# A change to a kernel

A Trainium2 kernel in Tile. Each change is traced through the code before it is run; then its result is given, and at the end why.

## The inputs

From the reference program:

~~~python
D_MODEL = 1024
BATCH = 1
SEQ = 512
DEPTH = 2
N_A = DEPTH // 2
N_B = DEPTH - N_A
CONV_WIDTH = 31
N_HEADS = 8
HEAD_DIM = 64
V_DIM = 2 * HEAD_DIM
QK_WIDTH = 2 * N_HEADS * HEAD_DIM
V_WIDTH = N_HEADS * V_DIM
N_BUCKETS = 32
MAX_DISTANCE = 128
Q_BLOCK = 128
N_EXPERTS = 16
N_GROUPS = 4
EXPERTS_PER_GROUP = N_EXPERTS // N_GROUPS
TOP_K = 2
D_EXPERT = 512
ALPHA = (2.0 * DEPTH) ** 0.25
BETA = (8.0 * DEPTH) ** -0.25
LN_EPS = 1e-5
kernel_name = "yoco_conformer_diffattn_grouped_moe"
_drawn_inputs = setup_inputs
def setup_inputs(seed: int = 0) -> dict:
    key = jax.random.key(seed)
    ks = jax.random.split(key, 32)
    nrm = jax.random.normal
    D, f32 = D_MODEL, jnp.float32
    w_kv_k = nrm(ks[9], (D, QK_WIDTH), f32) * D ** -0.5
    w_kv_v = nrm(ks[10], (D, V_WIDTH), f32) * D ** -0.5 * BETA
    return {
        "x": nrm(ks[0], (BATCH, SEQ, D), f32),
        "a_w_pw1": nrm(ks[1], (N_A, D, 2 * D), f32) * D ** -0.5,
        "a_b_pw1": 0.02 * nrm(ks[2], (N_A, 2 * D), f32),
        "a_w_dw": nrm(ks[3], (N_A, CONV_WIDTH, D), f32) * CONV_WIDTH ** -0.5,
        "a_b_dw": 0.02 * nrm(ks[4], (N_A, D), f32),
        "a_ln_g": 1.0 + 0.02 * nrm(ks[5], (N_A, D), f32),
        "a_ln_b": 0.02 * nrm(ks[6], (N_A, D), f32),
        "a_w_pw2": nrm(ks[7], (N_A, D, D), f32) * D ** -0.5 * BETA,
        "a_b_pw2": 0.02 * nrm(ks[8], (N_A, D), f32),
        "w_kv": jnp.concatenate([w_kv_k, w_kv_v], axis=1),
        "b_w_q": nrm(ks[11], (N_B, D, QK_WIDTH), f32) * D ** -0.5,
        "b_lambda": 0.1 * nrm(ks[12], (N_B, 4, HEAD_DIM), f32),
        "b_subln_g": 1.0 + 0.02 * nrm(ks[13], (N_B, V_DIM), f32),
        "b_w_o": nrm(ks[14], (N_B, V_WIDTH, D), f32) * V_WIDTH ** -0.5 * BETA,
        "rel_bias": 0.5 * nrm(ks[15], (N_BUCKETS, N_HEADS), f32),
        "ln_mix_g": 1.0 + 0.02 * nrm(ks[16], (DEPTH, D), f32),
        "ln_mix_b": 0.02 * nrm(ks[17], (DEPTH, D), f32),
        "ln_ffn_g": 1.0 + 0.02 * nrm(ks[18], (DEPTH, D), f32),
        "ln_ffn_b": 0.02 * nrm(ks[19], (DEPTH, D), f32),
        "router_w": nrm(ks[20], (D, N_EXPERTS), f32) * D ** -0.5,
        "router_bias": 0.01 * nrm(ks[21], (N_EXPERTS,), f32),
        "moe_w_gate": nrm(ks[22], (DEPTH, N_EXPERTS, D, D_EXPERT), f32) * D ** -0.5,
        "moe_w_up": nrm(ks[23], (DEPTH, N_EXPERTS, D, D_EXPERT), f32) * D ** -0.5,
        "moe_w_down": nrm(ks[24], (DEPTH, N_EXPERTS, D_EXPERT, D), f32) * D_EXPERT ** -0.5 * BETA,
    }
def setup_inputs(seed=0):
    import zlib
    import numpy as np
    out = dict(_drawn_inputs(seed))
    spreads = {}
    factors = {'a_b_pw1': 3.638, 'b_subln_g': 4.482}
    for name, (base, spread) in spreads.items():
        noise = np.random.default_rng([zlib.crc32(name.encode()), seed]).standard_normal(out[name].shape)
        drawn = base * np.exp(spread * noise) if base else spread * noise
        out[name] = __import__('jax').numpy.asarray(drawn.astype(out[name].dtype))
    for name, factor in factors.items():
        out[name] = (out[name] * factor).astype(out[name].dtype)
    return out
~~~

## The kernel

This version passes the check below. Parts that the changes do not touch are left out, as marked.

~~~python
import math
from contextlib import ExitStack
import numpy as np
import concourse.bass as bass
import concourse.tile as tile
from concourse import mybir
from concourse._compat import with_exitstack
F32 = mybir.dt.float32
F32R = mybir.dt.float32r
F16 = mybir.dt.float16
I32 = mybir.dt.int32
AF = mybir.ActivationFunctionType
ALU = mybir.AluOpType
AX = mybir.AxisListType
PSUM = bass.MemoryType.PSUM
DRAM = bass.MemoryType.DRAM
P = 128
D = 1024
T = 512
NT = T // P
KC = D // P
TAPS = 31
HEADS = 8
E = 16
NG = 4
F = 512
EPS = 1e-5
ALPHA = 4.0 ** 0.25
LAM0 = 0.8 - 0.6 * math.exp(-0.3 * 1)
BIG = 1.0e30
MAX_EXTRA = 7
RAW = 4
PE_CHUNKS = (5, 6, 7)
C_ID, C_TRI, C_IOTA, C_TID, C_REV, C_EXP, C_T16 = 0, 128, 256, 384, 388, 404, 420
C_W = 676
L_REL = 384
def shape_constants():
    c = np.zeros((P, C_W), np.float32)
    p = np.arange(P)
# ... lines 40 to 53 left out
    for i in range(L_REL):
        if rel[i] >= 0:
            oh[bucket[i], i] += 1
            oh[31, i] -= 1
        else:
            oh[32, i] = -BIG
    return c, oh
@with_exitstack
def trunk(ctx: ExitStack, tc, x, a_w_pw1, a_b_pw1, a_w_dw, a_b_dw, a_ln_g, a_ln_b, a_w_pw2, a_b_pw2,
          w_kv, b_w_q, b_lambda, b_subln_g, b_w_o, rel_bias,
          ln_mix_g, ln_mix_b, ln_ffn_g, ln_ffn_b,
          router_w, router_bias, moe_w_gate, moe_w_up, moe_w_down, cst, relhot, out):
    nc = tc.nc
    V, A, G, S, PE = nc.vector, nc.scalar, nc.gpsimd, nc.sync, nc.tensor
    uid = [0]
    def nm(s):
        uid[0] += 1
        return f"{s}_{uid[0]}"
    cp = ctx.enter_context(tc.tile_pool(name="cp", bufs=1))
    ring = ctx.enter_context(tc.tile_pool(name="ring", bufs=4))
    pst = ExitStack()
    psum = {}
    def psum_plan(**tags):
        pst.close()
        p = pst.enter_context(tc.tile_pool(name=nm("ps"), bufs=1, space=PSUM, reuse_waits="tile"))
        psum.clear()
        for t, n in tags.items():
            psum[t] = (p, n)
    dr = ctx.enter_context(tc.tile_pool(name="dr", bufs=1, space=DRAM))
    def pbank(tag, shape):
        p, n = psum[tag]
        return p.tile(shape, F32, tag=tag, name=nm(tag), bufs=n)
    def bank(shape):
        return pbank("mm", shape)
    def tbank(shape):
        return pbank("tp", shape)
    psum_plan(mm=6, tp=2)
    def piece(src, shape):
        raw = ring.tile(shape, F32, tag="raw", name=nm("raw"), bufs=RAW)
        if isinstance(src, (list, tuple)):
            for i, part in enumerate(src):
                S.dma_start(raw[:, i], part)
        else:
            S.dma_start(raw, src)
        hi = ring.tile(shape, F32R, tag="hi", name=nm("hi"))
        lo = ring.tile(shape, F32R, tag="lo", name=nm("lo"))
        A.activation(hi, raw, AF.Copy)
        V.tensor_tensor(lo, raw, hi.bitcast(F32), op=ALU.subtract)
        return hi, lo
    def split(hi, lo, src):
        A.activation(hi, src, AF.Copy)
        V.tensor_tensor(lo, src, hi.bitcast(F32), op=ALU.subtract)
    def dense_pieces(w, c0):
        v = w[:, c0:c0 + 512].rearrange("(h j p) c -> h p j c", h=2, p=P)
        return [piece(v[h], [P, 4, 512]) for h in range(2)]
    def mm3(acc, sh, sl, mh, ml, first, last):
        PE.matmul(acc, sh, mh, start=first, stop=False)
        PE.matmul(acc, sh, ml, start=False, stop=False)
        PE.matmul(acc, sl, mh, start=False, stop=last)
    xs = [dr.tile([T, D], F32, name=f"xs{i}") for i in range(3)]
    ys = [dr.tile([T, D], F32, name=f"ys{i}") for i in range(2)]
    brel = dr.tile([HEADS, P, L_REL], F32, name="brel")
    ident = cp.tile([P, P], F32, name="ident")
    A.dma_start(ident, cst[:, C_ID:C_ID + P])
    cs = cp.tile([P, C_W - P], F32, name="cs")
# ... lines 119 to 122 left out
    mhalf = cp.tile([P, 8], F32, name="mhalf")
    V.memset(mhalf, -0.5)
    ones = cp.tile([P, P], F32, name="ones")
    V.memset(ones, 1.0)
    ones16 = cp.tile([P, P], F16, name="ones16")
    V.memset(ones16, 1.0)
    tri16 = cp.tile([P, P], F16, name="tri16")
    V.tensor_copy(tri16, cs[:, C_TRI - P:C_TRI - P + P])
    iota1 = cp.tile([P, P], F16, name="iota1")
    V.tensor_copy(iota1, cs[:, C_IOTA - P:C_IOTA - P + P])
    tidp = cp.tile([P, NT], F16, name="tidp")
    V.tensor_scalar(tidp, tid, 1.0, None, op0=ALU.add)
    rw = cp.tile([P, KC, E], F32, name="rw")
    rb = cp.tile([P, E], F32, name="rb")
    def rstd_of(dst, var, n, scale=None):
        t = cp.tile([P, 8], F32, tag="rs_t", name=nm("rs_t"), bufs=4)
        if scale is None:
            V.tensor_scalar(t[:, :n], var, EPS, None, op0=ALU.add)
        else:
            V.tensor_scalar(t[:, :n], var, scale, EPS, op0=ALU.mult, op1=ALU.add)
        G.tensor_tensor(dst, t[:, :n], mhalf[:, :n], op=ALU.pow)
    def layer_norm(r, g_bc, b_bc):
        st = cp.tile([P, 2, 6], F32, tag="ln_st", name=nm("ln_st"), bufs=4)
        for h in range(2):
            V.bn_stats(st[:, h], r[:, h * 512:(h + 1) * 512])
        mv = cp.tile([P, 2], F32, tag="ln_mv", name=nm("ln_mv"), bufs=4)
        V.bn_aggr(mv, st)
        rs = cp.tile([P, 1], F32, tag="ln_rs", name=nm("ln_rs"), bufs=4)
        rstd_of(rs, mv[:, 1:2], 1)
        for h in range(2):
            c = slice(h * 512, (h + 1) * 512)
            V.scalar_tensor_tensor(r[:, c], r[:, c], mv[:, 0:1], g_bc[:, c], op0=ALU.subtract, op1=ALU.mult)
        for h in range(2):
            c = slice(h * 512, (h + 1) * 512)
            V.scalar_tensor_tensor(r[:, c], r[:, c], rs[:, 0:1], b_bc[:, c], op0=ALU.mult, op1=ALU.add)
    def vec_bc(pool, src, name):
        t = pool.tile([P, D], F32, name=nm(name), tag=name)
        S.dma_start(t, src[None, :].to_broadcast([P, D]))
        return t
    def transpose_tokens(dsts, src, strided):
        v = src.rearrange("t (p j) -> t j p", j=KC) if strided else src.rearrange("t (j p) -> t j p", p=P)
        for h in range(2):
            pt = tbank([P, 4, P])
            for j in range(4):
                PE.transpose(pt[:, j], v[:, 4 * h + j], ident)
            dsts(h, pt)
    def router_logits(lg, tb, xt, pool, bufs=2):
        rxT = pool.tile([P, KC, P], F32, tag="rxT", name=nm("rxT"), bufs=bufs)
        transpose_tokens(lambda h, pt: A.activation(rxT[:, 4 * h:4 * h + 4], pt, AF.Copy), xt, False)
        pl = tbank([P, E])
        for j in range(KC):
            PE.matmul(pl, rxT[:, j], rw[:, j], start=(j == 0), stop=(j == KC - 1))
        V.tensor_copy(lg[:, tb], pl)
    def t4(name, shape, dt=F32):
        return cp.tile(shape, dt, tag=name, name=nm(name))
    def route(lg):
        rev_b = rev[:, None, :].to_broadcast([P, NT, E])
        aff = t4("aff", [P, NT, E])
        A.activation(aff, lg, AF.Sigmoid)
        sel = t4("sel", [P, NT, E])
        V.tensor_tensor(sel, aff, rb[:, None, :].to_broadcast([P, NT, E]), op=ALU.add)
        s5 = sel.rearrange("p t (g a b) -> p (t g) a b", g=NG, a=2)
        mx = t4("gmx", [P, NT * NG, 2])
        mn = t4("gmn", [P, NT * NG, 2])
        V.tensor_tensor(mx, s5[:, :, :, 0], s5[:, :, :, 1], op=ALU.max)
        V.tensor_tensor(mn, s5[:, :, :, 0], s5[:, :, :, 1], op=ALU.min)
        q1 = t4("gq1", [P, NT * NG])
        q2 = t4("gq2", [P, NT * NG])
        q3 = t4("gq3", [P, NT * NG])
        V.tensor_tensor(q2, mx[:, :, 0], mx[:, :, 1], op=ALU.min)
        V.tensor_tensor(q3, mn[:, :, 0], mn[:, :, 1], op=ALU.max)
        V.tensor_tensor(q1, mx[:, :, 0], mx[:, :, 1], op=ALU.max)
        V.tensor_tensor(q2, q2, q3, op=ALU.max)
        V.tensor_tensor(q1, q1, q2, op=ALU.add)
        q1v = q1.rearrange("p (t g) -> p t g", g=NG)
        m1 = t4("gm1", [P, NT, 1])
        def first_hot(dst, key, revb, n, op):
            V.tensor_reduce(m1, key, axis=AX.X, op=ALU.max)
            V.tensor_tensor(dst, key, m1.to_broadcast([P, NT, n]), op=ALU.is_equal)
            V.tensor_tensor(dst, dst, revb, op=ALU.mult)
            V.tensor_reduce(m1, dst, axis=AX.X, op=ALU.max)
            V.tensor_tensor(dst, dst, m1.to_broadcast([P, NT, n]), op=op)
        gn = t4("gn", [P, NT, NG])
        first_hot(gn, q1v, rev[:, None, 0:NG].to_broadcast([P, NT, NG]), NG, ALU.not_equal)
        s4 = sel.rearrange("p t (g e) -> p t g e", g=NG)
        V.scalar_tensor_tensor(s4, gn[:, :, :, None].to_broadcast([P, NT, NG, 4]), -BIG, s4, op0=ALU.mult, op1=ALU.add)
        o1 = t4("o1", [P, NT, E])
        o2 = t4("o2", [P, NT, E])
        first_hot(o1, sel, rev_b, E, ALU.is_equal)
        V.scalar_tensor_tensor(sel, o1, -4.0 * BIG, sel, op0=ALU.mult, op1=ALU.add)
        first_hot(o2, sel, rev_b, E, ALU.is_equal)
        msk = t4("msk", [P, NT, E], F16)
        V.tensor_tensor(msk, o1, o2, op=ALU.add)
        pc = bank([P, NT + 1, E])
        PE.matmul(pc[:, 0:NT], tri16, msk, start=True, stop=False)
        for b in range(NT - 1):
            PE.matmul(pc[:, b + 1:NT], ones16, msk[:, b:b + 1].to_broadcast([P, NT - 1 - b, E]),
                      start=False, stop=(b == NT - 2))
        pos = t4("pos", [P, NT, E])
        V.scalar_tensor_tensor(pos, pc[:, 0:NT], 1.0, msk, op0=ALU.add, op1=ALU.mult)
        for b in range(NT):
            PE.matmul(pc[:, NT], ones16, msk[:, b], start=(b == 0), stop=(b == NT - 1))
        return dict(pos=pos, msk=msk, aff=aff, pc=pc, m1=m1, gt=o1)
    def route_gates(R):
        g, m1 = R["gt"], R["m1"]
        V.tensor_tensor(g, R["aff"], R["msk"], op=ALU.mult)
        V.tensor_reduce(m1, g, axis=AX.X, op=ALU.add)
        V.reciprocal(m1, m1)
        V.tensor_tensor(g, g, m1.to_broadcast([P, NT, E]), op=ALU.mult)
        gp = t4("gp", [P, NT, E, 3], F16)
        V.tensor_copy(gp[:, :, :, 0], g)
        for k in (1, 2):
            V.tensor_tensor(g, g, gp[:, :, :, k - 1], op=ALU.subtract)
            V.tensor_scalar(g, g, 4096.0, None, op0=ALU.mult)
            V.tensor_copy(gp[:, :, :, k], g)
        R["gp"] = gp
        cnt = t4("cnt", [P, E])
        V.tensor_copy(cnt, R["pc"][:, NT])
        nb = t4("nb", [P, E])
        nb2 = t4("nb2", [P, E])
        V.tensor_scalar(nb, cnt, float(P), None, op0=ALU.is_gt)
        for k in (2, 3):
            V.tensor_scalar(nb2, cnt, float(k * P), None, op0=ALU.is_gt)
            V.tensor_tensor(nb, nb, nb2, op=ALU.add)
        nx = t4("nx", [P, 1])
        V.tensor_reduce(nx, nb, axis=AX.X, op=ALU.add)
        nxi = t4("nxi", [P, 1], I32)
        V.tensor_copy(nxi, nx)
        R["nb"], R["nxi"] = nb, nxi
    def moe(l, R, xsrc, ydst):
        with ExitStack() as st:
            mp = st.enter_context(tc.tile_pool(name=f"moe{l}", bufs=2, reuse_waits="tile"))
            xg_bufs = [mp.tile([P, D], F32, name=f"xg{i}_{l}", tag=f"xg{i}", bufs=1) for i in range(3)]
            for t in xg_bufs:
                G.memset(t, 0.0)
            def onehot(pcol):
                oh = mp.tile([P, NT, P], F16, tag="oh", name=nm("oh"), bufs=3)
                V.tensor_tensor(oh, iota1[:, None, :].to_broadcast([P, NT, P]),
                                pcol.to_broadcast([P, NT, P]), op=ALU.is_equal)
                return oh
            def slot_rows(ips, n):
                pad = mp.tile([P, 4], F32, tag="pad", name=nm("pad"))
                V.tensor_scalar(pad[:, :n], ips, 0.0, 4096.0, op0=ALU.is_equal, op1=ALU.mult)
                ix = mp.tile([P, 4], I32, tag="ix", name=nm("ix"), bufs=8)
                V.scalar_tensor_tensor(ix[:, :n], ips, -1.0, pad[:, :n], op0=ALU.add, op1=ALU.add)
                return ix
            def slot_gates(gps, n):
                sg = mp.tile([P, 4], F32, tag="sgate", name=nm("sgate"), bufs=8)
                t = mp.tile([P, 4], F32, tag="sgt", name=nm("sgt"))
                V.tensor_scalar(t[:, :n], gps[:, :, 2], 2.0 ** -24, None, op0=ALU.mult)
                V.scalar_tensor_tensor(t[:, :n], gps[:, :, 1], 2.0 ** -12, t[:, :n], op0=ALU.mult, op1=ALU.add)
                V.tensor_tensor(sg[:, :n], t[:, :n], gps[:, :, 0], op=ALU.add)
                return sg
            def gather(ixcol, i):
                xg = xg_bufs[i % 3]
                G.indirect_dma_start(out=xg, out_offset=None, in_=xsrc[:, :],
                                     in_offset=bass.IndirectOffsetOnAxis(ap=ixcol, axis=0),
                                     bounds_check=T - 1, oob_is_err=False)
                return xg
            def transposed(xg):
                xh = mp.tile([P, KC, P], F32R, tag="xgh", name=nm("xgh"))
                xl = mp.tile([P, KC, P], F32R, tag="xgl", name=nm("xgl"))
                transpose_tokens(lambda h, pt: split(xh[:, 4 * h:4 * h + 4], xl[:, 4 * h:4 * h + 4], pt), xg, True)
                return xh, xl
            def halves_in(w):
                v = w.rearrange("(p j) f -> p j f", j=KC)
                return [piece(v[:, 4 * h:4 * h + 4], [P, 4, F]) for h in range(2)]
            def halves_out(w):
                v = w.rearrange("(p j) d -> p j d", j=4)
                return [piece(v[:, 2 * h:2 * h + 2], [P, 2, D]) for h in range(2)]
            def project(xh, xl, w):
                acc = bank([P, F])
                for h in range(2):
                    wh, wl = w[h]
                    for j in range(4):
                        k = 4 * h + j
                        mm3(acc, xh[:, k], xl[:, k], wh[:, j], wl[:, j], k == 0, k == KC - 1)
                return acc
            def expert(wg, wu, wd, xT, ixcol, gcol):
                xh, xl = xT
                g = project(xh, xl, halves_in(wg))
                sg = mp.tile([P, F], F32, tag="sg", name=nm("sg"))
                A.activation(sg, g, AF.Silu)
                u = project(xh, xl, halves_in(wu))
                hh = mp.tile([P, F], F32, tag="hh", name=nm("hh"))
                V.tensor_tensor(hh, sg, u, op=ALU.mult)
                hT = mp.tile([P, 4, P], F32R, tag="hTh", name=nm("hTh"))
                hL = mp.tile([P, 4, P], F32R, tag="hTl", name=nm("hTl"))
                hv = hh.rearrange("t (p j) -> t j p", j=4)
                pt = tbank([P, 4, P])
                for j in range(4):
                    PE.transpose(pt[:, j], hv[:, j], ident)
                split(hT, hL, pt)
                wdp = halves_out(wd)
                y = mp.tile([P, D], F32, tag="y", name=nm("y"))
# ... lines 318 to 325 left out
                for n in range(2):
                    A.activation(y[:, n * 512:(n + 1) * 512], accs[n], AF.Copy, scale=gcol)
                G.indirect_dma_start(out=ydst[:, :], out_offset=bass.IndirectOffsetOnAxis(ap=ixcol, axis=0),
                                     in_=y, in_offset=None, bounds_check=T - 1, oob_is_err=False,
                                     compute_op=ALU.add)
            rows, gate = {}, {}
            def find_rows(es, ohs):
                ips = tbank([P, len(es)])
                for k, e in enumerate(es):
                    ohs[e] = onehot(R["pos"][:, :, e:e + 1])
                    for b in range(NT):
                        PE.matmul(ips[:, k:k + 1], ohs[e][:, b], tidp[:, b:b + 1], start=(b == 0), stop=(b == NT - 1))
                t = slot_rows(ips, len(es))
                for k, e in enumerate(es):
                    rows[e] = t[:, k:k + 1]
            def find_gates(es, ohs):
                gps = tbank([P, len(es), 3])
                for k, e in enumerate(es):
                    for b in range(NT):
                        PE.matmul(gps[:, k], ohs[e][:, b], R["gp"][:, b, e], start=(b == 0), stop=(b == NT - 1))
                t = slot_gates(gps, len(es))
                for k, e in enumerate(es):
                    gate[e] = t[:, k:k + 1]
            xT, ohs = {}, {}
            find_rows([0], ohs)
            xT[0] = transposed(gather(rows[0], 0))
            find_rows([1], ohs)
            nxt = gather(rows[1], 1)
            route_gates(R)
            n_ovf = nc.values_load(R["nxi"][0:1, 0:1], min_val=0, max_val=MAX_EXTRA)
            find_gates([0, 1], ohs)
            def extra_block(j):
                def t(name, shape, dt=F32):
                    return mp.tile(shape, dt, tag=name, name=nm(name), bufs=1)
                nb = R["nb"]
                pre3 = t("pre3", [P, E, E])
                V.tensor_tensor(pre3, cs[:, C_T16 - P:C_T16 - P + E * E].rearrange("p (a b) -> p a b", a=E),
                                nb[:, None, :].to_broadcast([P, E, E]), op=ALU.mult)
                pre = t("pre", [P, E])
                V.tensor_reduce(pre, pre3, axis=AX.X, op=ALU.add)
                pin = t("pin", [P, E])
                V.tensor_tensor(pin, pre, nb, op=ALU.add)
                s1 = t("ovs1", [P, E])
                V.tensor_scalar(s1, pre, float(j), None, op0=ALU.is_le)
                hot = t("ovhot", [P, E])
                V.scalar_tensor_tensor(hot, pin, float(j), s1, op0=ALU.is_gt, op1=ALU.mult)
                ev = t("ovev", [P, 1])
                V.tensor_tensor(s1, hot, eidx, op=ALU.mult)
                V.tensor_reduce(ev, s1, axis=AX.X, op=ALU.add)
                ei = t("ovei", [P, 1], I32)
                V.tensor_copy(ei, ev)
                er = nc.values_load(ei[0:1, 0:1], engines=(mybir.EngineType.SP,), min_val=0, max_val=E - 1)
                V.tensor_scalar(s1, pre, -float(P), float(P * (j + 1)), op0=ALU.mult, op1=ALU.add)
                V.tensor_tensor(s1, s1, hot, op=ALU.mult)
                off = t("ovoff", [P, 1])
                V.tensor_reduce(off, s1, axis=AX.X, op=ALU.add)
                hot_b = hot[:, None, :].to_broadcast([P, NT, E])
                w3 = t("ovw3", [P, NT, E])
                pj = t("ovpj", [P, NT, 1])
                V.tensor_tensor(w3, R["pos"], hot_b, op=ALU.mult)
                V.tensor_reduce(pj, w3, axis=AX.X, op=ALU.add)
                V.tensor_scalar(pj, pj, off[:, 0:1], None, op0=ALU.subtract)
                gj = t("ovgj", [P, NT, 3], F16)
                gj32 = t("ovgj32", [P, NT, 3])
                for k in range(3):
                    V.tensor_tensor(w3, R["gp"][:, :, :, k], hot_b, op=ALU.mult)
                    V.tensor_reduce(gj32[:, :, k:k + 1], w3, axis=AX.X, op=ALU.add)
                V.tensor_copy(gj, gj32)
                oh = onehot(pj)
                ips = tbank([P, 1])
                gps = tbank([P, 1, 3])
                for b in range(NT):
                    PE.matmul(ips, oh[:, b], tidp[:, b:b + 1], start=(b == 0), stop=(b == NT - 1))
                for b in range(NT):
                    PE.matmul(gps[:, 0], oh[:, b], gj[:, b], start=(b == 0), stop=(b == NT - 1))
                ix = slot_rows(ips, 1)
                sg = slot_gates(gps, 1)
                xg = gather(ix[:, 0:1], E + j)
                return dict(er=er, ix=ix, sg=sg, xg=xg)
            def run_extra(j, blk):
                with tc.If(n_ovf > j):
                    if blk is None:
                        blk = extra_block(j)
                    def dyn(w):
                        return w[l, bass.ds(blk["er"], 1)].rearrange("o a b -> (o a) b")
                    expert(dyn(moe_w_gate), dyn(moe_w_up), dyn(moe_w_down), transposed(blk["xg"]),
                           blk["ix"][:, 0:1], blk["sg"][:, 0:1])
                    if j + 1 < MAX_EXTRA:
                        run_extra(j + 1, None)
            groups = {0: [2, 3], 1: [4, 5, 6, 7], 5: [8, 9, 10, 11], 9: [12, 13, 14, 15]}
            first = None
            for e in range(E):
                if e in groups:
                    find_rows(groups[e], ohs)
                    find_gates(groups[e], ohs)
                cur = nxt
                if e + 2 < E:
                    nxt = gather(rows[e + 2], e + 2)
                expert(moe_w_gate[l, e], moe_w_up[l, e], moe_w_down[l, e], xT[e], rows[e], gate[e])
                if e + 1 < E:
                    xT[e + 1] = transposed(cur)
                if e == E - 2:
                    first = extra_block(0)
            run_extra(0, first)
    def combine(pool, ysrc, tb, g_bc, b_bc):
        r = pool.tile([P, D], F32, tag="cr", name=nm("cr"), bufs=4)
        S.dma_start(r, ysrc[P * tb:P * (tb + 1)])
        layer_norm(r, g_bc, b_bc)
        return r
    def out_norm(l, st):
        p = st.enter_context(tc.tile_pool(name=f"on{l}", bufs=1, side="right", reuse_waits="tile"))
        return vec_bc(p, ln_ffn_g[l], f"gf{l}"), vec_bc(p, ln_ffn_b[l], f"bf{l}")
    sb0, sb1 = ExitStack(), ExitStack()
    w1 = a_w_pw1[0]
    w2 = a_w_pw2[0]
    with tc.tile_pool(name="m0", bufs=1) as m0:
        xt = [m0.tile([P, D], F32, name=f"xt{b}") for b in range(NT)]
        for b in range(NT):
            S.dma_start(xt[b], x[0, P * b:P * (b + 1)])
        xh = m0.tile([P, KC, T], F32R, tag="Ah", name="xh")
        xl = m0.tile([P, KC, T], F32R, tag="Al", name="xl")
        y = m0.tile([P, KC, T], F32, name="yconv")
        vt = cp.tile([P, 41], F32, name="vt")
        with tc.tile_pool(name="m0a", bufs=1) as ma:
            wT = ma.tile([P, KC, 32], F32, name="wT")
            A.dma_start(rw, router_w.rearrange("(j p) e -> p j e", p=P))
            A.dma_start(rb, router_bias[None, :].to_broadcast([P, E]))
            for b in range(NT):
                tsl = slice(P * b, P * (b + 1))
                transpose_tokens(lambda h, pt: split(xh[:, 4 * h:4 * h + 4, tsl], xl[:, 4 * h:4 * h + 4, tsl], pt),
                                 xt[b], False)
            h = ma.tile([P, KC, T + TAPS - 1], F32, name="hglu")
            G.memset(h[:, :, 0:TAPS - 1], 0.0)
            for half in range(2):
                wa = dense_pieces(w1, 512 * half)
                if half == 0:
                    vr = ring.tile([41, P], F32, tag="raw", name="vr", bufs=RAW)
# ... lines 463 to 467 left out
                    wr = ring.tile([TAPS, D], F32, tag="raw", name="wr", bufs=RAW)
# ... lines 469 to 472 left out
                    for q in range(2):
                        pt = tbank([P, 4, 32])
                        for j in range(4):
                            c = 4 * q + j
                            PE.transpose(pt[:, j, 0:TAPS], wr[:, c * P:(c + 1) * P], ident[0:TAPS, 0:TAPS])
                        V.tensor_copy(wT[:, 4 * q:4 * q + 4, 0:TAPS], pt[:, :, 0:TAPS])
                accs = []
                for cc in range(4):
                    acc = bank([P, T])
                    for k in range(KC):
                        wh, wl = wa[k // 4]
                        sl = slice(cc * P, (cc + 1) * P)
                        mm3(acc, wh[:, k % 4, sl], wl[:, k % 4, sl], xh[:, k], xl[:, k], k == 0, k == KC - 1)
                    accs.append(acc)
                wg = dense_pieces(w1, D + 512 * half)
                for cc in range(4):
                    c = 4 * half + cc
# ... lines 490 to 494 left out
                    sg = ma.tile([P, T], F32, tag="sig", name=nm("sig"), bufs=1)
                    A.activation(sg, acc, AF.Sigmoid, bias=vt[:, 8 + c:9 + c])
                    V.scalar_tensor_tensor(h[:, c, TAPS - 1:], accs[cc], vt[:, c:c + 1], sg,
                                           op0=ALU.add, op1=ALU.mult)
            bp2 = vec_bc(m0, a_b_pw2[0], "bp2")
            for b in range(NT):
                A.activation(xt[b], xt[b], AF.Copy, scale=ALPHA)
                G.tensor_tensor(xt[b], xt[b], bp2, op=ALU.add)
            wTh = ma.tile([P, KC, 32], F32R, name="wTh")
            wTl = ma.tile([P, KC, 32], F32R, name="wTl")
            split(wTh[:, :, 0:TAPS], wTl[:, :, 0:TAPS], wT[:, :, 0:TAPS])
            for c in PE_CHUNKS:
                hh = ma.tile([P, T + 30], F32R, tag="hh", name=nm("hh"))
                hl = ma.tile([P, T + 30], F32R, tag="hl", name=nm("hl"))
                split(hh, hl, h[:, c])
                acc = bank([P, T])
                for q in range(2):
                    n = 16 - q
                    dg = []
                    for tag, w in (("hi", wTh), ("lo", wTl)):
                        d = ring.tile([P, 16, P], F32R, tag=tag, name=nm("dg"))
                        G.affine_select(d[:, 0:n], w.bitcast(F32)[:, c, 16 * q:16 * q + n, None].to_broadcast([P, n, P]),
                                        pattern=[[0, n], [-1, P]], compare_op=ALU.is_equal, fill=0.0, base=0,
                                        channel_multiplier=1)
                        dg.append(d)
                    for i in range(n):
                        w = 16 * q + i
                        mm3(acc, dg[0][:, i], dg[1][:, i], hh[:, w:w + T], hl[:, w:w + T], w == 0, w == TAPS - 1)
                A.activation(y[:, c], acc, AF.Identity, bias=vt[:, 16 + c:17 + c])
            for c in range(KC):
                if c not in PE_CHUNKS:
                    V.tensor_scalar(y[:, c], h[:, c, 0:T], wT[:, c, 0:1], vt[:, 16 + c:17 + c],
                                    op0=ALU.mult, op1=ALU.add)
                    for w in range(1, TAPS):
                        V.scalar_tensor_tensor(y[:, c], h[:, c, w:w + T], wT[:, c, w:w + 1], y[:, c],
                                               op0=ALU.mult, op1=ALU.add)
        with tc.tile_pool(name="m0b", bufs=1, reuse_waits="tile") as mb:
            w2p = [dense_pieces(w2, 512 * n) for n in range(2)]
            g0 = vec_bc(mb, ln_mix_g[0], "g0")
            b0 = vec_bc(mb, ln_mix_b[0], "b0")
            st = cp.tile([P, NT, 2, 6], F32, name="cst6")
            for hf in range(2):
                for b in range(NT):
                    pt = tbank([P, 4, P])
                    for j in range(4):
                        PE.transpose(pt[:, j], y[:, 4 * hf + j, P * b:P * (b + 1)], ident)
                    V.bn_stats(st[:, b, hf], pt)
            mv = cp.tile([P, NT, 2], F32, name="cmv")
            for b in range(NT):
                V.bn_aggr(mv[:, b], st[:, b])
            rs = cp.tile([P, NT], F32, name="crs")
            rstd_of(rs, mv[:, :, 1], NT)
            pm = bank([P, T])
            pr = bank([P, T])
            for dst, col in ((pm, mv[:, :, 0:1]), (pr, rs[:, :, None])):
                dm = mb.tile([P, NT, P], F32, tag="dm", name=nm("dm"), bufs=1)
                V.tensor_tensor(dm, ident[:, None, :].to_broadcast([P, NT, P]), col.to_broadcast([P, NT, P]), op=ALU.mult)
                PE.matmul(dst, ones, dm.rearrange("p a b -> p (a b)"), start=True, stop=True)
            sh = m0.tile([P, KC, T], F32R, tag="Ah", name="sh")
            sl_ = m0.tile([P, KC, T], F32R, tag="Al", name="sl")
            lg = cp.tile([P, NT, E], F32, tag="lg", name=nm("lg"))
            def pw2(acc, b, n, k):
                wh, wl = w2p[n][k // 4]
                tsl = slice(P * b, P * (b + 1))
                mm3(acc, sh[:, k, tsl], sl_[:, k, tsl], wh[:, k % 4], wl[:, k % 4], k == 0, k == KC - 1)
            early = {(b, n): bank([P, 512]) for b in range(2) for n in range(2)}
            for c in range(KC):
                V.tensor_tensor(y[:, c], y[:, c], pm, op=ALU.subtract)
                V.tensor_tensor(y[:, c], y[:, c], pr, op=ALU.mult)
                A.activation(y[:, c], y[:, c], AF.Silu, scale=vt[:, 24 + c:25 + c], bias=vt[:, 32 + c:33 + c])
                split(sh[:, c], sl_[:, c], y[:, c])
                for b, n in early:
                    pw2(early[b, n], b, n, c)
            for b in range(NT):
                tsl = slice(P * b, P * (b + 1))
                for n in range(2):
                    if b < 2:
                        acc = early[b, n]
                    else:
                        acc = bank([P, 512])
                        for k in range(KC):
# ... lines 576 to 578 left out
                layer_norm(xt[b], g0, b0)
                S.dma_start(xs[0][tsl], xt[b])
                router_logits(lg, b, xt[b], mb, 1)
                A.activation(xt[b], xt[b], AF.Copy, scale=ALPHA)
                S.dma_start(ys[0][tsl], xt[b])
            rel = mb.tile([33, HEADS], F32, name="rel")
            V.memset(rel, 1.0)
            A.dma_start(rel[0:32], rel_bias)
            rh = mb.tile([33, L_REL], F32, name="rh")
            A.dma_start(rh, relhot)
            for h in range(HEADS):
                rbc = mb.tile([33, P], F32, tag="rbc", name=nm("rbc"), bufs=2)
# ... lines 591 to 593 left out
                bb = mb.tile([P, L_REL], F32, tag="bb", name=nm("bb"), bufs=2)
                V.tensor_copy(bb, pb)
                S.dma_start(brel[h], bb)
            lam4 = mb.tile([P, 4, 64], F32, name="lam4")
            A.dma_start(lam4, b_lambda[0][None, :, :].to_broadcast([P, 4, 64]))
            lj = mb.tile([P, 64], F32, name="lj")
            l2 = cp.tile([P, 2], F32, name="l2")
# ... lines 601 to 604 left out
            nlam = cp.tile([P, 1], F32, name="nlam")
            V.tensor_tensor(nlam, l2[:, 1:2], l2[:, 0:1], op=ALU.subtract)
            V.tensor_scalar(nlam, nlam, -LAM0, None, op0=ALU.add)
            sub = cp.tile([P, 1], F32, name="sub")
            V.tensor_scalar(sub, vt[:, 40:41], 1.0 - LAM0, None, op0=ALU.mult)
            R = route(lg)
    moe(0, R, xs[0], ys[0])
    with ExitStack() as st:
        xst = ExitStack()
        xp = xst.enter_context(tc.tile_pool(name="m1x", bufs=1, side="right", reuse_waits="tile"))
        xh = xp.tile([P, KC, T], F32R, name="xh1")
        xl = xp.tile([P, KC, T], F32R, name="xl1")
        gf, bf = out_norm(0, sb0)
        with tc.tile_pool(name="cmb0", bufs=1, reuse_waits="tile") as cb:
            for b in range(NT):
                tsl = slice(P * b, P * (b + 1))
                r = combine(cb, ys[0], b, gf, bf)
                S.dma_start(xs[1][tsl], r)
                transpose_tokens(lambda h, pt: split(xh[:, 4 * h:4 * h + 4, tsl], xl[:, 4 * h:4 * h + 4, tsl], pt),
                                 r, False)
        sb0.close()
        at = st.enter_context(tc.tile_pool(name="m1a", bufs=1, reuse_waits="tile"))
        vv = at.tile([P, NT, D], F32, name="vv")
        ob = at.tile([P, NT, HEADS, P], F32, name="ob")
        bias = at.tile([P, HEADS, 2 * P], F32, name="bias")
        br = brel[:, :, :]
        S.dma_start(bias, bass.AP(tensor=br.tensor, offset=br.offset + P - 1,
                                  ap=[[L_REL - 1, P], [L_REL * P, HEADS], [1, 2 * P]]))
        psum_plan(sc=2, po=1, tp=1, mm=2)
        def value_proj(n):
            wv = dense_pieces(w_kv, D + 512 * n)
            for b in range(NT):
                tsl = slice(P * b, P * (b + 1))
                acc = bank([P, 512])
                for k in range(KC):
                    wh, wl = wv[k // 4]
                    mm3(acc, xh[:, k, tsl], xl[:, k, tsl], wh[:, k % 4], wl[:, k % 4], k == 0, k == KC - 1)
                A.activation(vv[:, b, 512 * n:512 * (n + 1)], acc, AF.Copy)
                yield
        pair = {}
        def qk_proj(j):
            for name, w, sc in (("kT", w_kv[:, 0:D], 1.0), ("qT", b_w_q[0], 0.125)):
                dst = at.tile([P, 2, T], F32, tag=name, name=nm(name), bufs=2)
                pair[name, j] = dst
                wk = w.rearrange("(k p) (m c) -> m p k c", p=P, m=2)
                wh, wl = piece([wk[m][:, :, P * j:P * (j + 1)] for m in range(2)], [P, 2, KC, P])
                for m in range(2):
                    acc = bank([P, T])
                    for k in range(KC):
                        mm3(acc, wh[:, m, k], wl[:, m, k], xh[:, k], xl[:, k], k == 0, k == KC - 1)
                    A.activation(dst[:, m], acc, AF.Copy, scale=sc)
                    yield
        row = {}
        def scores(i, h):
            tsl = slice(P * i, P * (i + 1))
            nk = P * (i + 1)
            nbias = min(nk, 2 * P)
# ... lines 662 to 664 left out
            for m in range(2):
                PE.matmul(sc[:, m, 0:nk], qT[bp:bp + 64, m, tsl], kT[bp:bp + 64, m, 0:nk], start=True, stop=True)
            V.tensor_tensor(sc[:, :, nk - nbias:nk], sc[:, :, nk - nbias:nk],
                            bias[:, h:h + 1, 2 * P - nbias:2 * P].to_broadcast([P, 2, nbias]), op=ALU.add)
            ng = cp.tile([P, 2], F32, tag="ng", name=nm("ng"), bufs=4)
            V.tensor_reduce(ng, sc[:, :, 0:nk], axis=AX.X, op=ALU.max, negate=True)
            sm = cp.tile([P, 2], F32, tag="sm", name=nm("sm"), bufs=4)
            pp = []
            for m in range(2):
                p = at.tile([P, T], F32, tag=f"p{m}", name=nm("p"), bufs=2)
                A.activation(p[:, 0:nk], sc[:, m, 0:nk], AF.Exp, bias=ng[:, m:m + 1], accum_out=sm[:, m:m + 1])
                pp.append(p)
            rr = cp.tile([P, 2], F32, tag="rr", name=nm("rr"), bufs=8)
            V.reciprocal(rr, sm)
            cf = cp.tile([P, 1], F32, tag="cf", name=nm("cf"), bufs=4)
# ... lines 680 to 683 left out
        def turn(i, h):
            u = row[i, h]
            pt = tbank([P, 4, P])
            for kb in range(i + 1):
                PE.transpose(pt[:, kb], u["p"][:, P * kb:P * (kb + 1)], ident)
            aT = at.tile([P, 4, P], F32, tag="aT", name=nm("aT"), bufs=2)
            A.activation(aT[:, 0:i + 1], pt[:, 0:i + 1], AF.Copy)
            u["aT"] = aT
        def values(i, h):
# ... lines 693 to 698 left out
            if h % 2 == 1:
                o2 = ob[:, i, h - 1:h + 1]
                for k in range(2):
                    A.activation(o2[:, k], po[:, k], AF.Copy, scale=row[i, h - 1 + k]["rr"][:, 0:1])
                ss = cp.tile([P, 2], F32, tag="ss", name=nm("ss"), bufs=4)
                for k in range(2):
                    junk = at.tile([P, P], F32, tag="junk", name=nm("junk"), bufs=2)
                    A.activation(junk, o2[:, k], AF.Square, accum_out=ss[:, k:k + 1])
                fs = cp.tile([P, 2], F32, tag="fs", name=nm("fs"), bufs=4)
                rstd_of(fs, ss, 2, scale=1.0 / P)
                V.tensor_tensor(o2, o2, fs[:, :, None].to_broadcast([P, 2, P]), op=ALU.mult)
        def attend(j, filler):
            units = [(i, h) for i in reversed(range(NT)) for h in (2 * j, 2 * j + 1)]
            n = len(units)
            for s in range(n + 2):
                if s < n:
                    scores(*units[s])
                if 0 <= s - 1 < n:
                    turn(*units[s - 1])
                if s >= 2:
                    values(*units[s - 2])
                    yield units[s - 2]
                if filler and next(filler[0], "end") == "end":
                    filler.pop(0)
            while filler:
                for _ in filler.pop(0):
                    pass
        def drain(gen):
            for _ in gen:
                pass
        def then(*gens):
            for g in gens:
                yield from g
        drain(value_proj(0))
        drain(qk_proj(0))
        drain(attend(0, [then(value_proj(1), qk_proj(1))]))
        drain(attend(1, [qk_proj(2)]))
        drain(attend(2, [qk_proj(3)]))
        xst.close()
        ot = st.enter_context(tc.tile_pool(name="m1o", bufs=1, side="right", reuse_waits="tile"))
        g1 = vec_bc(ot, ln_mix_g[1], "g1")
        b1 = vec_bc(ot, ln_mix_b[1], "b1")
        wo = [dense_pieces(b_w_o[0], 512 * n) for n in range(2)]
        lg = cp.tile([P, NT, E], F32, tag="lg", name=nm("lg"))
        def close_row(i):
            tsl = slice(P * i, P * (i + 1))
            xr = ot.tile([P, D], F32, tag="xr1", name=nm("xr1"), bufs=2)
            S.dma_start(xr, xs[1][tsl])
            oh_ = ot.tile([P, KC, P], F32R, tag="oTh", name=nm("oTh"), bufs=1)
            ol_ = ot.tile([P, KC, P], F32R, tag="oTl", name=nm("oTl"), bufs=1)
            def osplit(h, pt):
                d = slice(4 * h, 4 * h + 4)
                A.activation(oh_[:, d], pt, AF.Copy, scale=sub[:, 0:1])
                V.scalar_tensor_tensor(ol_[:, d], pt, sub[:, 0:1], oh_[:, d].bitcast(F32),
                                       op0=ALU.mult, op1=ALU.subtract)
            transpose_tokens(osplit, ob[:, i].rearrange("t h d -> t (h d)"), False)
            yield
            for n in range(2):
                acc = bank([P, 512])
                for k in range(KC):
                    wh, wl = wo[n][k // 4]
                    mm3(acc, oh_[:, k], ol_[:, k], wh[:, k % 4], wl[:, k % 4], k == 0, k == KC - 1)
                c = slice(512 * n, 512 * (n + 1))
                V.scalar_tensor_tensor(xr[:, c], xr[:, c], ALPHA, acc, op0=ALU.mult, op1=ALU.add)
                yield
            layer_norm(xr, g1, b1)
            S.dma_start(xs[2][tsl], xr)
            router_logits(lg, i, xr, ot, 1)
            A.activation(xr, xr, AF.Copy, scale=ALPHA)
            S.dma_start(ys[1][tsl], xr)
        rows = []
        for i, h in attend(3, rows):
            if h == HEADS - 1:
                rows.append(close_row(i))
        psum_plan(mm=6, tp=2)
        R = route(lg)
    gf, bf = out_norm(1, sb1)
    moe(1, R, xs[2], ys[1])
    with tc.tile_pool(name="cmb1", bufs=1, reuse_waits="tile") as cb:
        for b in range(NT):
            r = combine(cb, ys[1], b, gf, bf)
            S.dma_start(out[0, P * b:P * (b + 1)], r)
    sb1.close()
    pst.close()
_INS = ["x", "a_w_pw1", "a_b_pw1", "a_w_dw", "a_b_dw", "a_ln_g", "a_ln_b", "a_w_pw2", "a_b_pw2",
        "w_kv", "b_w_q", "b_lambda", "b_subln_g", "b_w_o", "rel_bias",
        "ln_mix_g", "ln_mix_b", "ln_ffn_g", "ln_ffn_b",
        "router_w", "router_bias", "moe_w_gate", "moe_w_up", "moe_w_down"]
def kernel(**inputs):
    import concourse.bacc as bacc
    from concourse.bass_utils import run_bass_kernel_spmd
    nc = bacc.Bacc("TRN2", target_bir_lowering=False, num_devices=1)
    arrays, args = {}, []
    cst, relhot = shape_constants()
    for name in _INS + ["cst", "relhot"]:
        a = np.ascontiguousarray({"cst": cst, "relhot": relhot}[name] if name in ("cst", "relhot") else inputs[name])
        arrays[f"in_{name}"] = a
        args.append(nc.dram_tensor(f"in_{name}", a.shape, mybir.dt.from_np(a.dtype), kind="ExternalInput").ap())
    args.append(nc.dram_tensor("out", (1, T, D), F32, kind="ExternalOutput").ap())
    with tile.TileContext(nc) as tc:
        trunk(tc, *args)
    r = run_bass_kernel_spmd(nc, [arrays], core_ids=[0])
    return r.results[0]["out"]
~~~

## The check

Each version is built for the chip and then run in the instruction-level simulator with its race detector on. The run must end, and the outputs must be finite and agree with the reference within bounds. A version can fail by a data race, a semaphore race, a deadlock, NaN or inf, wrong values, a read of memory that it has not written, or a refusal by the build. The simulator fills memory that was never written with NaN and refuses most reads of bytes that still belong to an earlier tile. Tile gives a tile its slot at its first write; tiles of one tag take their slots in the order in which the code first writes them, while other ready work may be reordered; a deadlock over slots is found when the kernel is built.

## Change 1, to the kernel above

~~~diff
--- before.py
+++ after.py
@@ -30,6 +30,7 @@
 BIG = 1.0e30
 MAX_EXTRA = 7
 RAW = 4
+SPLITS = 2
 PE_CHUNKS = (5, 6, 7)
 C_ID, C_TRI, C_IOTA, C_TID, C_REV, C_EXP, C_T16 = 0, 128, 256, 384, 388, 404, 420
 C_W = 676
@@ -88,8 +89,13 @@
     def tbank(shape):
         return pbank("tp", shape)
     psum_plan(mm=6, tp=2)
+    spare = []
+    nxt = {}
     def piece(src, shape):
-        raw = ring.tile(shape, F32, tag="raw", name=nm("raw"), bufs=RAW)
+        if False:
+            raw = spare[-1].tile(shape, F32, tag="raw", name=nm("raw"), bufs=RAW)
+        else:
+            raw = ring.tile(shape, F32, tag="raw", name=nm("raw"), bufs=RAW)
         if isinstance(src, (list, tuple)):
             for i, part in enumerate(src):
                 S.dma_start(raw[:, i], part)
@@ -97,8 +103,9 @@
             S.dma_start(raw, src)
         hi = ring.tile(shape, F32R, tag="hi", name=nm("hi"))
         lo = ring.tile(shape, F32R, tag="lo", name=nm("lo"))
-        A.activation(hi, raw, AF.Copy)
-        V.tensor_tensor(lo, raw, hi.bitcast(F32), op=ALU.subtract)
+        n = shape[1] // SPLITS
+        for i in range(SPLITS):
+            split(hi[:, i * n:(i + 1) * n], lo[:, i * n:(i + 1) * n], raw[:, i * n:(i + 1) * n])
         return hi, lo
     def split(hi, lo, src):
         A.activation(hi, src, AF.Copy)
@@ -249,9 +256,11 @@
         nxi = t4("nxi", [P, 1], I32)
         V.tensor_copy(nxi, nx)
         R["nb"], R["nxi"] = nb, nxi
-    def moe(l, R, xsrc, ydst):
+    def moe(l, R, xsrc, ydst, ahead):
         with ExitStack() as st:
             mp = st.enter_context(tc.tile_pool(name=f"moe{l}", bufs=2, reuse_waits="tile"))
+            spare.append(st.enter_context(tc.tile_pool(name=f"raw{l}", bufs=1, reuse_waits="tile")))
+            st.callback(spare.pop)
             xg_bufs = [mp.tile([P, D], F32, name=f"xg{i}_{l}", tag=f"xg{i}", bufs=1) for i in range(3)]
             for t in xg_bufs:
                 G.memset(t, 0.0)
@@ -426,14 +435,15 @@
                     xT[e + 1] = transposed(cur)
                 if e == E - 2:
                     first = extra_block(0)
+            ahead()
             run_extra(0, first)
     def combine(pool, ysrc, tb, g_bc, b_bc):
         r = pool.tile([P, D], F32, tag="cr", name=nm("cr"), bufs=4)
-        S.dma_start(r, ysrc[P * tb:P * (tb + 1)])
+        nxt["load"] = S.dma_start(r, ysrc[P * tb:P * (tb + 1)])
         layer_norm(r, g_bc, b_bc)
         return r
     def out_norm(l, st):
-        p = st.enter_context(tc.tile_pool(name=f"on{l}", bufs=1, side="right", reuse_waits="tile"))
+        p = st.enter_context(tc.tile_pool(name=f"on{l}", bufs=1, reuse_waits="tile"))
         return vec_bc(p, ln_ffn_g[l], f"gf{l}"), vec_bc(p, ln_ffn_b[l], f"bf{l}")
     sb0, sb1 = ExitStack(), ExitStack()
     w1 = a_w_pw1[0]
@@ -521,11 +531,12 @@
                         w = 16 * q + i
                         mm3(acc, dg[0][:, i], dg[1][:, i], hh[:, w:w + T], hl[:, w:w + T], w == 0, w == TAPS - 1)
                 A.activation(y[:, c], acc, AF.Identity, bias=vt[:, 16 + c:17 + c])
-            for c in range(KC):
-                if c not in PE_CHUNKS:
+            for cs_ in ((0, 1), (2, 3, 4)):
+                for c in cs_:
                     V.tensor_scalar(y[:, c], h[:, c, 0:T], wT[:, c, 0:1], vt[:, 16 + c:17 + c],
                                     op0=ALU.mult, op1=ALU.add)
-                    for w in range(1, TAPS):
+                for w in range(1, TAPS):
+                    for c in cs_:
                         V.scalar_tensor_tensor(y[:, c], h[:, c, w:w + T], wT[:, c, w:w + 1], y[:, c],
                                                op0=ALU.mult, op1=ALU.add)
         with tc.tile_pool(name="m0b", bufs=1, reuse_waits="tile") as mb:
@@ -608,13 +619,17 @@
             sub = cp.tile([P, 1], F32, name="sub")
             V.tensor_scalar(sub, vt[:, 40:41], 1.0 - LAM0, None, op0=ALU.mult)
             R = route(lg)
-    moe(0, R, xs[0], ys[0])
+    def ahead0():
+        spare_, spare[:] = list(spare), []
+        nxt["wv"] = dense_pieces(w_kv, D)
+        spare[:] = spare_
+    gf, bf = out_norm(0, sb0)
+    moe(0, R, xs[0], ys[0], ahead0)
     with ExitStack() as st:
         xst = ExitStack()
         xp = xst.enter_context(tc.tile_pool(name="m1x", bufs=1, side="right", reuse_waits="tile"))
         xh = xp.tile([P, KC, T], F32R, name="xh1")
         xl = xp.tile([P, KC, T], F32R, name="xl1")
-        gf, bf = out_norm(0, sb0)
         with tc.tile_pool(name="cmb0", bufs=1, reuse_waits="tile") as cb:
             for b in range(NT):
                 tsl = slice(P * b, P * (b + 1))
@@ -632,7 +647,7 @@
                                   ap=[[L_REL - 1, P], [L_REL * P, HEADS], [1, 2 * P]]))
         psum_plan(sc=2, po=1, tp=1, mm=2)
         def value_proj(n):
-            wv = dense_pieces(w_kv, D + 512 * n)
+            wv = dense_pieces(w_kv, D + 512 * n) if n else nxt["wv"]
             for b in range(NT):
                 tsl = slice(P * b, P * (b + 1))
                 acc = bank([P, 512])
@@ -729,8 +744,9 @@
         def then(*gens):
             for g in gens:
                 yield from g
-        drain(value_proj(0))
-        drain(qk_proj(0))
+        with tc.issue_after(nxt["load"].ins):
+            drain(value_proj(0))
+            drain(qk_proj(0))
         drain(attend(0, [then(value_proj(1), qk_proj(1))]))
         drain(attend(1, [qk_proj(2)]))
         drain(attend(2, [qk_proj(3)]))
@@ -740,18 +756,19 @@
         b1 = vec_bc(ot, ln_mix_b[1], "b1")
         wo = [dense_pieces(b_w_o[0], 512 * n) for n in range(2)]
         lg = cp.tile([P, NT, E], F32, tag="lg", name=nm("lg"))
+        late = []
         def close_row(i):
             tsl = slice(P * i, P * (i + 1))
-            xr = ot.tile([P, D], F32, tag="xr1", name=nm("xr1"), bufs=2)
-            S.dma_start(xr, xs[1][tsl])
-            oh_ = ot.tile([P, KC, P], F32R, tag="oTh", name=nm("oTh"), bufs=1)
-            ol_ = ot.tile([P, KC, P], F32R, tag="oTl", name=nm("oTl"), bufs=1)
+            oh_ = ot.tile([P, KC, P], F32R, tag="oTh", name=nm("oTh"), bufs=2)
+            ol_ = ot.tile([P, KC, P], F32R, tag="oTl", name=nm("oTl"), bufs=2)
+            xr = ob[:, i].rearrange("t h d -> t (h d)")
             def osplit(h, pt):
                 d = slice(4 * h, 4 * h + 4)
                 A.activation(oh_[:, d], pt, AF.Copy, scale=sub[:, 0:1])
                 V.scalar_tensor_tensor(ol_[:, d], pt, sub[:, 0:1], oh_[:, d].bitcast(F32),
                                        op0=ALU.mult, op1=ALU.subtract)
-            transpose_tokens(osplit, ob[:, i].rearrange("t h d -> t (h d)"), False)
+            transpose_tokens(osplit, xr, False)
+            S.dma_start(xr, xs[1][tsl])
             yield
             for n in range(2):
                 acc = bank([P, 512])
@@ -760,20 +777,26 @@
                     mm3(acc, oh_[:, k], ol_[:, k], wh[:, k % 4], wl[:, k % 4], k == 0, k == KC - 1)
                 c = slice(512 * n, 512 * (n + 1))
                 V.scalar_tensor_tensor(xr[:, c], xr[:, c], ALPHA, acc, op0=ALU.mult, op1=ALU.add)
-                yield
+                if n == 0:
+                    yield
             layer_norm(xr, g1, b1)
             S.dma_start(xs[2][tsl], xr)
-            router_logits(lg, i, xr, ot, 1)
-            A.activation(xr, xr, AF.Copy, scale=ALPHA)
-            S.dma_start(ys[1][tsl], xr)
+            if late:
+                late.pop()()
+            def finish():
+                router_logits(lg, i, xr, ot, 1)
+                A.activation(xr, xr, AF.Copy, scale=ALPHA)
+                S.dma_start(ys[1][tsl], xr)
+            late.append(finish)
         rows = []
         for i, h in attend(3, rows):
             if h == HEADS - 1:
                 rows.append(close_row(i))
+        late.pop()()
         psum_plan(mm=6, tp=2)
         R = route(lg)
     gf, bf = out_norm(1, sb1)
-    moe(1, R, xs[2], ys[1])
+    moe(1, R, xs[2], ys[1], lambda: None)
     with tc.tile_pool(name="cmb1", bufs=1, reuse_waits="tile") as cb:
         for b in range(NT):
             r = combine(cb, ys[1], b, gf, bf)
~~~

### Trace

1. Hunks in order.
 - `SPLITS = 2`: a Python constant.
 - `spare`, `nxt`, `if False:` in `piece`: raw still comes from `ring`, tag `raw`.
 - `piece` splits hi/lo in two slices of dim 1.
 - `moe` gains `ahead` and a pool `raw{l}`; `ahead()` runs before `run_extra`.
 - `combine` records its load in `nxt["load"]`; `out_norm` moves from the right to the left side.
 - The conv taps of chunks (0,1) and (2,3,4) are interleaved.
 - `ahead0` loads `w_kv[:, D:D+512]` into ring hi/lo; `out_norm(0, sb0)` moves before `moe(0)`.
 - `value_proj(0)` takes `nxt["wv"]`; `issue_after` wraps `value_proj(0)` and `qk_proj(0)`.
 - `close_row`: `xr` becomes a view of `ob[:, i]`, oTh/oTl go to two slots, one yield goes, and the router part is deferred through `late`.
 - `moe(1)` gets an empty lambda.

2. Does `n = shape[1] // SPLITS` cover every shape? [P,4,512] gives n=2, slices 0:2 and 2:4. [P,2,D] gives n=1, slices 0:1 and 1:2. [P,2,KC,P] gives n=1, where the DMAs fill raw[:,0] and raw[:,1]. All bytes of hi and lo are written. `split` is defined after `piece` but before any call. The operands are ScalarE SBUF fp32 to F32R and VectorE SBUF to F32R, the same dtypes as the removed pair. Each lo slice reads only the hi slice written just before it.

3. Name collisions: `moe` assigns its own `nxt = gather(...)`, which is local, and reads the outer dict nowhere. `combine` and `ahead0` use the outer dict by item. The loop name `cs_` leaves `cs` alone, which `extra_block` still reads. `spare` holds one pool in `moe`; `ahead0` empties it, restores it, and the callback pops it. With `if False`, no tile is ever drawn from `raw{l}`, so it has no bytes. It is opened last and closed first.

4. Pool nesting on the left. `on0` opens after `m0` has closed; `moe0` and `raw0` open and close above it; `cmb0` opens and closes above it; then `sb0.close()` finds it on top, before `at` opens. `xp` sits alone on the right until `xst.close()`, and `ot` follows there. For layer 1, `at` and `ot` close at the end of the `with`, then `on1`, `moe1`, `cmb1`, `sb1.close()`. Nesting holds on both sides.

5. Space. `on0` adds two [P,1024] fp32 tiles, 8 KiB, under `moe(0)`. In the passing code `moe(1)` already ran with `on1` open, over the same `cp`, `ring` and `mp` tags, so `moe(0)` reaches the same total. In `ot`, oTh and oTl add 4096 bytes each and xr1 with two slots of 4096 bytes goes: net zero.

6. Who writes gf and bf before `combine` reads them? `vec_bc` DMAs them in `out_norm(0, sb0)` under the same names, and nothing rebinds gf or bf until `out_norm(1, sb1)`. Their region was m0's; the waits on the earlier tiles come with the reuse.

7. Can the ring deadlock with `wv` held across `run_extra`? hi has 4 slots and lo 4. After expert 15 every earlier piece has had its last read traced. `ahead0` takes two of each. In an extra block `halves_in(wg)` takes the two remaining, `project` reads them; `halves_in(wu)` needs two and gets those just released; then `halves_out(wd)` likewise. At most two are live besides `wv`, which makes 4. A strict rotation would send wu to wv's slots, whose readers come after the If, and that would be a cycle. Slots, however, are allocated from a free pool, so the freed pair serves. The nested levels j=1..6 repeat the same count. raw is free once split, as `wv` keeps only hi and lo.

8. Is `wv` right and written on both branches? `ahead()` stands outside `tc.If(n_ovf > j)`, so the pieces are made unconditionally. For n=0 the old slice was `D + 512 * 0`, the new `dense_pieces(w_kv, D)`: equal. value_proj(1) still loads its own, after the readers of `wv` are traced. `qk_proj(0)` takes one piece per weight, two in all; no slot waits on later code.

9. `issue_after(nxt["load"].ins)`. At that point `nxt["load"]` is the load of b=3 of `cmb0`, on SP. The block's SP instructions are the DMAs of `qk_proj(0)`. Each is put behind the load. Does the load depend on any of them? It waits on `ys[0]` from the MoE and on one of four `cr` slots, used once each. All of that is earlier code, so no cycle. The load lies after the last If, in the same straight code. The edge only adds order on SP; data waits remain Tile's.

10. Conv: for c in (0,1), the initial `tensor_scalar` runs for both, then w=1 for c=0 and c=1, up to w=30. For each y[:, c] the sequence over w is as before, so rounding is unchanged. Chunks 0..4 are covered and 5..7 stay on `PE_CHUNKS`. The Trainium skill says the DRAIN alone does not protect a same-engine read after write; Tile traces each in-place dependence and adds the wait, at distance two or three now instead of one.

11. `close_row` aliasing. Is `ob[:, i]` complete and unused when overwritten? It is appended at the yield of (i,7) after `values(i,7)`, which writes heads 6 and 7; heads 0..5 came from attend 0..2. Later `values` write smaller i. The two `transpose_tokens` halves read xr, then `S.dma_start(xr, xs[1][tsl])` writes it: a write after read that Tile traces on the same tile. `xs[1][tsl]` was stored under `cmb0`. A DMA to SBUF is legal, and [P,1024] matches. Then xr = ALPHA*xr + acc for columns 0:512 and 512:1024, as before. osplit works from PSUM, not from the overwritten bytes.

12. Generator trips. In attend(3), n=8, s=0..9. Row 3 is appended at s=3: s=3 runs transposes and load, s=4 the n=0 half, s=5 the n=1 half, norm, and end. Row 2 is appended at s=5 before that `next`, starts at s=6, ends at s=8. Row 1, appended at s=7, starts at s=9. Row 0 is appended at s=9. The `while filler` loop finishes row 1, then row 0. Row bodies never overlap, so two oTh slots suffice.

13. `late`: row 3 finds it empty and stores finish(3); row 2 runs finish(3) and stores finish(2); row 1 runs finish(2); row 0 runs finish(1); the outer `late.pop()()` runs finish(0). Each closure holds its own i and xr. All four lg[:, i] and ys[1] blocks are thus written before `route(lg)` and `moe(1)`. The last finish comes before `psum_plan(mm=6, tp=2)`, so `tbank` still finds a live pool. Its one `tp` slot is used by pt, pt, pl in turn, each read right after being written. rxT has one slot, with readers traced before the next row. ys[1] gets ALPHA times the normalised xr after the router transposes and the xs[2] store read it; Tile orders the in-place scale behind both.

14. Partly omitted lines in `expert`, `scores` and `values` are not touched by the diff and are not judged.

15. Weighing: no fault was found that any printed line forces. The riskiest new access is holding `wv` in two hi and two lo ring slots across the nested If blocks; it closes because `halves_in(wu)` follows the last `mm3` of `project` on wg, which frees two slots. Next is the overwrite of `ob[:, i]`, closed by `S.dma_start(xr, xs[1][tsl])` standing after `transpose_tokens(osplit, xr, False)`. The forecast is that the version passes, with a remaining chance of a slot deadlock or a builder complaint.

Verdict before the run: it passes the check (chance of passing: 84 in 100).

### Result

The version deadlocked.

~~~text
DeadlockException: Deadlock detected!
Tile hi_788_4780 (needed by I-4761, BassTileConditionalBlock from kernel.py::415) is waiting for a slot of tag 'hi' of pool 'ring' (bufs=4); only 2 of that tag's slots are held (by hi_778_4747, hi_781_4755), but this control-flow block can't start until as many are free as its body uses.
If the tiles on a line above must be live at the same time, raise bufs= for their tag or give some of them another tag.
  line 821, in kernel: with tile.TileContext(nc) as tc:
~~~

## Trying a fix

The message reports `hi_788_4780`, needed by conditional block I-4761, while `hi_778_4747` and `hi_781_4755` hold 2 of the 4 `hi` slots. `ahead()` stands before `run_extra(0, first)`, so `dense_pieces(w_kv, D)` takes those two, and their readers in `value_proj(0)` come after the block. The block must have all the slots its body uses before it starts. Its gate, up and down weights make two pieces each, and each `expert` draws six from the tag's four slots. Step 7 instead counted slots freed inside the body. Only 2 are free and neither side can advance. `lo` has the same count. A repair can keep the early pieces out of the ring until the If has ended. Moving `ahead()` behind it needs no extra space, unlike more `bufs`, and still loads before `cmb0`.

~~~diff
--- before.py
+++ after.py
@@ -436,6 +436,6 @@
                 if e == E - 2:
                     first = extra_block(0)
+            run_extra(0, first)
             ahead()
-            run_extra(0, first)
     def combine(pool, ysrc, tb, g_bc, b_bc):
         r = pool.tile([P, D], F32, tag="cr", name=nm("cr"), bufs=4)
~~~

The If now finds all four `hi` and four `lo` slots free, as in the passing kernel. Afterwards `ahead0` takes two of each, and `qk_proj(0)` takes the other two, so no later ring tile blocks the readers of `nxt["wv"]`. No bytes are added. The remaining risk is a second deadlock or refusal, from `issue_after`, the moved `on0` pool or the late router steps, which the first deadlock may have hidden. A pass is expected. Chance of passing: 88 in 100.

The patched version passed the check.

The exchange changes only whether the two early pieces are live across the If, and with it the deadlock is gone. The check found no second fault behind it; nothing ran on a chip. For the check, the patch cures the fault. It keeps the load ahead of `cmb0` but gives up issuing it before the extra blocks. The same run passed the change's other hunks together, which proves none of them alone.

## Why change 1 failed

The deciding rule is stated by the message: a conditional block starts only when as many slots of a tag are free as its body uses. Two free slots did not suffice, although step 7 found at most two of the body's own pieces live at once. The exact demand is not printed: it is more than two, and four is likely. Before the change, `value_proj(0)` made its own pieces after the `tc.If`, and every earlier ring piece had its last reader ahead of the block, so all four slots could come free.

On a chip. The build stops while the instructions are being ordered, so no program exists and nothing reaches a chip.

The trace in hindsight. Step 7 went wrong. It found the right place and even named a cycle, then dismissed it with "Slots, however, are allocated from a free pool, so the freed pair serves." It counted the tiles live at one moment inside the body and assumed, without checking, that slots freed inside the If would do while `wv` held the rest from outside.

The printed code gave the warning: `ahead()` stood directly before `run_extra(0, first)`, and the only readers of `nxt["wv"]` stood after it. Step 8 confirmed that `wv` is made outside `tc.If(n_ovf > j)` and is always written, but its clause "no slot waits on later code" is false: the slots that the block needed were held until readers in `value_proj(0)`, which come after the block. Step 15 repeated the false closure. Exchanging the two calls, as the patched version does, keeps the load ahead of `cmb0`; the order of the load and the block was the fault, not the idea of loading early.

To carry over. When a prefetch leaves tiles live across a `tc.If` whose body draws the same tag, compare the slots left free at block entry with what the block must find free at its start, and do not count on slots that the body frees as it runs. That demand is not the number of draws either: the passing kernel draws six pieces per `expert` from four slots. Then check whether the held tiles' readers come after the block or depend on its results.
